# A change to a kernel

A Trainium2 kernel in raw Bass. Each change is traced through the code before it is run; then its result is given, and at the end why.

## The inputs

From the reference program:

~~~python
D_MODEL = 1024
BATCH = 1
SEQ = 256
DEPTH = 2
HEAD_DIM = 64
HGRN_WIDTH = D_MODEL // 4
HGRN_HEADS = HGRN_WIDTH // HEAD_DIM
HGRN_KEY_DIM = HEAD_DIM
HGRN_VAL_DIM = HEAD_DIM
HGRN_KEY_WIDTH = HGRN_HEADS * HGRN_KEY_DIM
HGRN_CHUNK = 64
ATTN_WIDTH = 3 * D_MODEL // 8
ATTN_HEADS = ATTN_WIDTH // HEAD_DIM
DILATED_PAIRS = ((128, 1), (512, 4), (2048, 16))
ATTN_BLOCK = 128
NUM_BUCKETS = 32
MAX_DISTANCE = 2048
SSM_WIDTH = D_MODEL - HGRN_WIDTH - ATTN_WIDTH
SSM_HEADS = SSM_WIDTH // HEAD_DIM
SSM_GROUPS = 2
SSM_STATE = 128
SSM_CONV = 4
SSM_CHUNK = 64
SSM_CONV_CH = SSM_WIDTH + 2 * SSM_GROUPS * SSM_STATE
MIX_WIDTH = HGRN_WIDTH + ATTN_WIDTH + SSM_WIDTH
IN_SIZES = (HGRN_KEY_WIDTH, HGRN_KEY_WIDTH, HGRN_WIDTH, HGRN_WIDTH, ATTN_WIDTH, ATTN_WIDTH, ATTN_WIDTH, SSM_WIDTH, SSM_CONV_CH, SSM_HEADS)
IN_COLS = 2 * HGRN_KEY_WIDTH + 2 * HGRN_WIDTH + 3 * ATTN_WIDTH + SSM_WIDTH + SSM_CONV_CH + SSM_HEADS
PEER_HEADS = 8
PEER_NKEYS = 128
PEER_DKEY = 128
def setup_inputs(seed=0):
    out = dict(first_inputs(seed))
    for name, value in second_inputs(seed + 1).items():
        if name != "x":
            out[name + "_2"] = value
    return out
def setup_inputs(seed=0):
    import zlib
    import numpy as np
    out = dict(_drawn_inputs(seed))
    spreads = {}
    factors = {'hgrn_norm_w': 6.446,
     'q_norm_w': 8.0,
     'k_norm_w': 8.0,
     'rel_bias': 3.554,
     'ssm_d': 5.503,
     'ssm_norm_w': 3.073,
     'ffn_norm_w': 8.0,
     'peer_w_query': 2.682,
     'peer_sub_keys': 2.692,
     'peer_down': 2.978,
     'peer_up': 2.681,
     'norm_mix_2': 4.598,
     'norm_ffn_2': 2.954,
     'norm_final_2': 8.21,
     'rg_conv_b_2': 3.059,
     'rg_b_a_2': 29.031,
     'rg_b_x_2': 22.028,
     'nsa_b_gate_2': 64.0,
     'nsa_pe_k_2': 64.0,
     'nsa_pe_v_2': 64.0}
    for name, (base, spread) in spreads.items():
        noise = np.random.default_rng([zlib.crc32(name.encode()), seed]).standard_normal(out[name].shape)
        drawn = base * np.exp(spread * noise) if base else spread * noise
        out[name] = jnp.asarray(drawn.astype(out[name].dtype))
    for name, factor in factors.items():
        out[name] = (out[name] * factor).astype(out[name].dtype)
    return out
~~~

## The kernel

This version passes the check below. Parts that the changes do not touch are left out, as marked.

~~~python
from contextlib import ExitStack
import numpy as np
import concourse.bass as bass
from concourse import mybir
F32 = mybir.dt.float32
U32 = mybir.dt.uint32
U8 = mybir.dt.uint8
ALU = mybir.AluOpType
ACT = mybir.ActivationFunctionType
AX = mybir.AxisListType
P = 128
T = 256
TT = T // P
D = 1024
# ... lines 15 to 27 left out
NKEYS = 128
# ... lines 29 to 42 left out
GT0, GT1, GT2 = 192, 160, 152
HALF = NKEYS // 2
GROUP = 4
GROUPS = DT_TOK // GROUP
TILES0, TILES1, TILES2 = 64, 32, 8
TILES = TILES0 + TILES1 + TILES2
GBUF = 4
CUT = tuple(HALF + 3 + 31 * n // 20 for n in range(GROUPS))
LATE_TILES = range(HALF, NKEYS, 2)
# ... lines 52 to 58 left out
LATE_ROWS_AT = 48
LATE_ROWS_PAIR = 70
PAIRS = NKEYS
# ... lines 62 to 69 left out
def group_of(j):
    return 0 if j < TILES0 else 1 if j < TILES0 + TILES1 else 2
# ... lines 72 to 93 left out
def program(nc, I, out):
    ctx = ExitStack()
    with ctx:
# ... lines 97 to 116 left out
        fold = sb("fold_parts", [P, 64 + 32 + 32])
# ... lines 118 to 122 left out
        bank = [ctx.enter_context(nc.psum_tensor(f"bank{i}", [P, 512], F32)) for i in range(8)]
# ... lines 124 to 181 left out
        at4 = Places(HALF * DT_TOK)
# ... lines 183 to 191 left out
        ACC, GX = at4(3, D), at4(2, D)
# ... lines 193 to 196 left out
        at4 = Places(NKEYS * DT_TOK + 2 * 2 * D)
        QT = at4(PH, T)
        at5 = Places(2 * TT * D)
        YG, RG_Y, XR, RG_R, RG_I, RG_T, RG_V, RG_A = (at5(KD, T) for _ in range(8))
        rt = at5(8, 8)
        at6 = Places(2 * TT * D)
        Q8 = at6(KD, T)
        KS = at6(NG, T)
        KW = at6(NG, NC + T + NC)
        VS = at6(2, TT, NG, HD + 1)
        GATE = at6(TT, 48)
        GV = at6(NH, 6)
        SB = at6(3, 798)
        CM = at6(2, 6, HD)
        PTN = at6(2, 1024)
        OA = at6(TT, D)
        HID = at6(2, 2, 30)
        CBIAS = at6(4)
        VC = at6(4, HD + 1)
        assert at5.at <= 24576 and at6.at <= 24576
        at6 = Places(24576)
        ZC = at6(2, 3, T)
        dcon = at6(798)
        valid = at6(TT)
        W2 = at6(2, HD)
        ncol = at6(16)
        nrow = at6(48 + D)
        scratch = ring[:, 2 * SLOT:3 * SLOT]
        IT = scratch[:, 0:3 * DT_TOK].rearrange("p (w t) -> p w t", t=DT_TOK)
        OH1 = scratch[:, 456:1992].rearrange("p (s t n) -> p s t n", s=3, n=P)
        OH2 = scratch[:, 1992:3528].rearrange("p (s t n) -> p s t n", s=3, n=P)
        LATE = scratch[:, 3528:3984].rearrange("p (s t) -> p s t", s=3)
        act_g = scratch[:, 768:1280].rearrange("p (s n) -> p s n", n=T)
        act_c = scratch[:, 1280:2304].rearrange("p (s n) -> p s n", n=T)
        SST = stat[:, 0:24]
        HST = stat[:, 160:184]
        YST = stat[:, 184:196]
        front_names = (
            "norm_squares norm_mean norm_root norm_scaled norm_turned norm_hidden "
            "proj_done proj_out_act proj_out_dve out_added "
            "toeplitz_loaded sel_loaded "
            "gate_exp forget_ready log_forget hgrn_taken ssm_taken mix_part level_exponent level_decay level_qk level_scores level_kept "
            "hgrn_product hgrn_mean hgrn_root hgrn_silu "
            "qk_mean qk_root qk_normed qk_turned qk_T att_scores att_negmax att_probs att_turned "
            "att_PT att_product "
            "conv_done xbc_act dt_bent dt_exp a_exp cum_done small_turned group_scores "
            "xs_turned xs_ready cum_rows decay_exponent decay_ready decayed_scores ssm_product z_silu ssm_mean ssm_root "
            "mix_turned mix_T key_scores scores_copied"
        ).split()
        stream_names = "step_loaded0 step_loaded1 step_loaded2 step_loaded3 step_used hidden_ready stream_added dve_chain".split()
        peer_names = (
            "gate_bent gate_exp_ready choice_ready choice_turned choice_T "
# ... lines 249 to 254 stand in the diff
            "cmp_hidden cmp_bias cmp_biased cmp_act cmp_out cmp_copied nsa_scores nsa_biased nsa_negmax nsa_probs "
            "nsa_turned nsa_PT nsa_product nsa_copied nsa_gates nsa_loaded final_out"
        ).split()
        names = front_names + stream_names + peer_names + mlp_names + late_names
        S = {n: ctx.enter_context(nc.semaphore(n)) for n in names}
        block_loaded = [ctx.enter_context(nc.semaphore(f"block_loaded{i}")) for i in range(SLOTS)]
        cols_loaded = ctx.enter_context(nc.semaphore("cols_loaded"))
        params_loaded = ctx.enter_context(nc.semaphore("params_loaded"))
        zeros_ready = ctx.enter_context(nc.semaphore("zeros_ready"))
        first_loaded = ctx.enter_context(nc.semaphore("first_loaded"))
        const_loaded = ctx.enter_context(nc.semaphore("const_loaded"))
        bias_product = ctx.enter_context(nc.semaphore("bias_product"))
        masks_ready = ctx.enter_context(nc.semaphore("masks_ready"))
        bounds_exp = ctx.enter_context(nc.semaphore("bounds_exp"))
        bounds_done = ctx.enter_context(nc.semaphore("bounds_done"))
        bias_ready = ctx.enter_context(nc.semaphore("bias_ready"))
        bias_stored = ctx.enter_context(nc.semaphore("bias_stored"))
        section_done = ctx.enter_context(nc.semaphore("section_done"))
        section_open = ctx.enter_context(nc.semaphore("section_open"))
        section_passed = ctx.enter_context(nc.semaphore("section_passed"))
        pack_moved = ctx.enter_context(nc.semaphore("pack_moved"))
        pair_loaded = [ctx.enter_context(nc.semaphore(f"pair_loaded{i}")) for i in range(GBUF)]
        out_stored = ctx.enter_context(nc.semaphore("out_stored"))
        toep_dram = nc.dram_tensor("distance_bias_scratch", (AH, 384), F32, kind="Internal").ap()
        block = ctx.enter_context(nc.Block())
        def section_end(eng, n):
            eng.drain().then_inc(section_done, 1)
            eng.wait_ge(section_open, n + 1)
            eng.sem_inc(section_passed, 1)
        @block.sync
        def _(sp):
            def block(n, b, load):
                s = slot_of(n, b)
                sp.dma_start(ring[:, s * SLOT:(s + 1) * SLOT], load(b)).then_inc(block_loaded[s], 16)
            def dense(n, load, loaded=SLOTS):
                for b in range(loaded, SECTION_BLOCKS[n]):
                    if b >= SLOTS:
                        sp.wait_ge(S["proj_done"], 2 * (b - SLOTS + 1) + 2 * (b == HYBRID_BLOCKS - 1))
                    block(n, b, load)
            def clear(group):
                for name in group:
                    sp.sem_clear(S[name])
            def mixer_loads():
                sp.dma_start(TOEP, bass.AP(tensor=toep_dram.tensor, offset=0, ap=[[1, P], [384, AH], [1, T]])).then_inc(
                    S["toeplitz_loaded"], 16)
                sp.dma_start(sel[0:SH, :, :], I["c_sel"]).then_inc(S["sel_loaded"], 16)
            def stream(n, steps, load, ahead=None):
                sp.wait_ge(S["proj_done"], 2 * SECTION_BLOCKS[n])
                for r in range(RING):
                    sp.dma_start(ring[:, r * 2048:(r + 1) * 2048], load(r)).then_inc(S[f"step_loaded{r}"], 16)
                if ahead:
                    sp.wait_ge(S["hidden_ready"], 1)
                    sp.wait_ge(S["hidden_act"], 1)
                    sp.wait_ge(S["hidden_gated"], 1)
                    clear(front_names)
                with sp.Fori(1, steps // RING) as it:
                    for r in range(RING):
                        sp.wait_ge(S["step_used"], it * RING + (r - RING + 1))
                        sp.dma_start(ring[:, r * 2048:(r + 1) * 2048], load(it * RING + r)).then_inc(
                            S[f"step_loaded{r}"], 16)
                if ahead:
                    for b in range(SLOTS):
                        sp.wait_ge(S["step_used"], steps - 2 if b == 0 else steps + 3)
                        block(n + 1, b, ahead)
            def peer(l, load, ahead):
                last_in_slot = {slot_of(l, b): b for b in range(HYBRID_BLOCKS)}
                for i in range(PAIRS):
                    r = buffer_of(l, i)
                    if i < RING:
                        sp.wait_ge(S["proj_done"], 2 * last_in_slot[r // 2] + 2)
                    elif i < PAIRS // 2 + RING:
                        sp.wait_ge(S["hidden_ready"], 2 * (i - RING + 1))
                    else:
                        sp.wait_ge(S["step_used"], i - RING + 1 - PAIRS // 2)
                    sp.dma_start(ring[:, r * 2048:(r + 1) * 2048], load(i)).then_inc(S[f"step_loaded{r}"], 16)
                    if i == PAIRS // 2 + 16:
                        sp.wait_ge(S["hidden_kept"], kept(NKEYS - 1))
                        sp.wait_ge(S["gated"], GROUPS)
# ... lines 333 to 338 stand in the diff
                    if b:
                        sp.wait_ge(S["step_used"], PAIRS // 2 - 4 + 2 * b)
                    block(l + 1, b, ahead)
            def section_clear(n, group):
                sp.wait_ge(section_done, n * 4 + 4)
                sp.sem_inc(section_passed, 1)
                clear(group)
                sp.drain().then_inc(section_open, 1)
            hybrid_block = [lambda b: I["dense_h"][0, b], lambda b: I["dense_h"][1, b]]
            sp.dma_start(X[:], I["x"].rearrange("b (t p) d -> p (b t) d", p=P)).then_inc(first_loaded, 16)
            sp.dma_start(ident[:], I["c_ident"]).then_inc(first_loaded, 16)
            block(0, 0, hybrid_block[0])
            for dst, name in ((lball, "lower_bounds_in"), (arena[:, 30300:31324].rearrange("p (l t) -> p l t", t=P), "c_masks"),
                              (causal, "c_causal"), (anti, "c_anti"), (iota, "c_iota")):
                sp.dma_start(dst[:], I[name]).then_inc(const_loaded, 16)
            sp.dma_start(arena[0:NUM_BUCKETS + 1, 31600:31600 + AH], I["rel_bias_aug"]).then_inc(const_loaded, 16)
            sp.dma_start(arena[0:NUM_BUCKETS + 1, 31700:31700 + 384], I["c_bucket"]).then_inc(const_loaded, 16)
            block(0, 1, hybrid_block[0])
            block(0, 2, hybrid_block[0])
            sp.wait_ge(bias_ready, 1)
            sp.dma_start(toep_dram, arena[0:AH, 32200:32200 + 384]).then_inc(bias_stored, 16)
            sp.wait_ge(bias_stored, 16)
            rg_block = lambda b: I["dense_rg"][b]
            nsa_block = lambda b: I["dense_nsa"][b]
# ... lines 363 to 369 stand in the diff
            section_clear(1, stream_names)
            for dst, name in ((ncol, "cols_nsa"), (nrow, "rows_nsa"), (ZC[:, :, 2, 0:32], "pe_nsa"), (W2[0:64], "w2_nsa"), (dcon, "c_distance"),
                              (valid, "c_valid")):
                src = I[name].partition_broadcast(P) if name == "rows_nsa" else I[name]
                sp.dma_start(dst, src).then_inc(S["nsa_loaded"], 16)
            dense(2, rg_block)
            stream(2, STEPS_MLP, lambda i: I["mlp"][0, i], nsa_block)
            section_clear(2, stream_names + mlp_names)
            dense(3, nsa_block)
            stream(3, STEPS_MLP, lambda i: I["mlp"][1, i])
            y = out["y"].rearrange("b (t p) d -> p (b t) d", p=P)
            for tt in range(TT):
                sp.wait_ge(S["final_out"], tt + 1)
                sp.dma_start(y[:, tt, :], XN[:, tt, :]).then_inc(out_stored, 16)
            sp.wait_ge(out_stored, 16 * TT)
        @block.tensor
        def _(pe):
            mm = nc.tensor.matmul
            section = [0]
            def turn(o, i, n=P):
                return nc.tensor.transpose(o, i, ident[0:n, 0:n])
            def norm(count):
                for _ in range(16):
                    mm(bank[1][:, 0:P], ident[:], ident[:], start=True, stop=True)
                for tt in range(TT):
                    pe.wait_ge(S["norm_scaled"], count * TT + tt + 1)
                    for kq in range(2):
                        for k in range(4):
                            last = turn(bank[tt * 2 + kq][:, k * P:(k + 1) * P],
                                        XN[:, tt, (kq * 4 + k) * P:(kq * 4 + k + 1) * P])
                        last.then_inc(S["norm_turned"], 1)
            def turn_rows(src, turned):
                for tt in range(TT):
                    for kq in range(2):
                        for k in range(4):
                            last = turn(bank[tt * 2 + kq][:, k * P:(k + 1) * P],
                                        src[:, tt, (kq * 4 + k) * P:(kq * 4 + k + 1) * P])
                        last.then_inc(turned, 1)
            def blk(b):
                s = slot_of(section[0], b)
                pe.wait_ge(block_loaded[s], 16 * loads_until(section[0], b))
                if b >= 2:
                    pe.wait_ge(S["proj_out_act"], b - 1)
                    pe.wait_ge(S["proj_out_dve"], b - 1)
                return ring[:, s * SLOT:(s + 1) * SLOT].rearrange("p (k n) -> p k n", k=KD)
            def rows(b, src, n=512, between={}):
                w = blk(b)
                for tt in range(TT):
                    for k in range(KD):
                        last = mm(bank[4 + 2 * (b % 2) + tt][:, 0:n], src[:, k, tt * P:(tt + 1) * P], w[:, k, 0:n],
                                  start=k == 0, stop=k == KD - 1)
                        if k < KD - 1 and (tt, k) in between:
# ... lines 422 to 442 left out
            def columns(b, tiles=4, small=0, between={}):
                w = blk(b)
                for j in range(tiles + bool(small)):
                    m = P if j < tiles else small
# ... lines 447 to 453 left out
            def stream(steps):
                outs = [bank[4 + o] for o in range(4)]
                def up(i, r):
# ... lines 457 to 460 left out
                    last.then_inc(S["hidden_ready"], 1)
# ... lines 462 to 484 left out
            def hybrid(l):
# ... lines 486 to 601 left out
                columns(2, tiles=3, small=SH, between={(1, 3): lambda: level(1), (2, 0): lambda: level(2), (2, 3): lambda: level(3),
# ... lines 603 to 679 left out
                pe.wait_ge(S["hidden_kept"], 2)
                for k in range(KD):
                    for rep in range(2):
                        mm(bank[4 + k // 4][64 * rep:64 * rep + 64, (k % 4) * P:(k % 4 + 1) * P], HT[:, k, GT0:T], ident[:],
                           start=True, stop=True)
                    for rep in range(4):
                        last = mm(bank[6 + k // 4][32 * rep:32 * rep + 32, (k % 4) * P:(k % 4 + 1) * P], HT[:, k, GT1:GT0], ident[:],
                                  start=True, stop=True)
                last.then_inc(S["pair_rows"], 1)
                peer(l)
            def peer(l):
                def hidden(s):
                    i, r = s // 2, buffer_of(l, s // 2)
                    pe.wait_ge(S[f"step_loaded{r}"], 16 * (i // RING + 1))
                    pe.wait_ge(S["hidden_kept"], kept(s - 3) if s >= 3 else 2)
                    w = ring[:, r * 2048 + (s % 2) * 1024:r * 2048 + (s % 2 + 1) * 1024]
                    for k in range(KD):
                        last = mm(bank[s % 3][:, 0:DT_TOK], w[:, k * P:(k + 1) * P], HT[:, k, 0:DT_TOK],
                                  start=k == 0, stop=k == KD - 1)
                    last.then_inc(S["hidden_ready"], 1)
                def gates(n):
                    pe.wait_ge(S["onehots_ready"], GROUP * (n + 1))
                    if n >= 5:
                        pe.wait_ge(S["gated"], n - 4)
                    for j in range(GROUP):
                        last = mm(bank[3 + n % 5][:, j * P:(j + 1) * P], OH1[:, n % 3, j, :], OH2[:, n % 3, j, :],
                                  start=True, stop=True)
                    last.then_inc(S["gates_product"], 1)
                def back(s):
                    i = NKEYS // 2 + s // 2
                    r = buffer_of(l, i)
                    pe.wait_ge(S[f"step_loaded{r}"], 16 * (i // RING + 1))
                    w = ring[:, r * 2048 + (s % 2) * 1024:r * 2048 + (s % 2 + 1) * 1024]
                    for k in range(KD):
                        last = mm(bank[4 + k // 2][:, (k % 2) * DT_TOK:(k % 2 + 1) * DT_TOK], w[:, k * P:(k + 1) * P], HACT[:, s, :],
                                  start=s == 0 and k % 2 == 0, stop=s == NKEYS - 1, skip_group_check=True)
                    if s % 2:
                        last.then_inc(S["step_used"], 1)
                    return last
                for s in range(CHOICE_AT):
                    hidden(s)
                pe.wait_ge(S["choice_ready"], 6)
                for w, src in enumerate((N1, N2, TS)):
                    turn(bank[3 + w][:, 0:P], src[:, 0, :, :].rearrange("p a b -> p (a b)"))
                    turn(bank[3 + w][:, P:DT_TOK], src[0:DT_TOK - P, 1, :, :].rearrange("p a b -> p (a b)"),
                         DT_TOK - P).then_inc(S["choice_turned"], 1)
                for s in range(CHOICE_AT, HALF):
                    hidden(s)
                for s in range(HALF, NKEYS):
                    hidden(s)
                    for n in range(GROUPS):
                        if CUT[n] == s:
                            gates(n)
                pe.wait_ge(S["gated"], GROUPS)
                pe.wait_ge(S["hidden_kept"], kept(CUT[-1] + 2))
                for s in range(NKEYS):
                    if s > CUT[0]:
                        pe.wait_ge(S["late_gated"], s - CUT[0])
                    back(s)
                    if s == LATE_ROWS_AT:
                        for k in range(KD):
# ... lines 741 to 746 stand in the diff
                            last = mm(bank[2 + q][:], pick8[0:TILES2, :], GX[0:TILES2, 0, q * 512:(q + 1) * 512], start=True, stop=True)
                        last.then_inc(S["pair_rows"], 1)
                pe.wait_ge(S["step_used"], PAIRS // 2)
# ... lines 750 to 756 stand in the diff
                for k in range(KD):
                    last = turn(bank[k // 4][:, (k % 4) * P:(k % 4 + 1) * P], OT[:, k, 0:P])
                last.then_inc(S["back_turned"], 1)
                for k in range(KD):
                    last = turn(bank[2 + k // 4][0:DT_TOK - P, (k % 4) * P:(k % 4 + 1) * P], OT[:, k, P:DT_TOK])
                last.then_inc(S["back_turned"], 1)
            for l in range(DEPTH):
                section[0] = l
                hybrid(l)
                section_end(pe, l)
            section[0] = DEPTH
            norm(0)
            pe.wait_ge(S["norm_hidden"], 4)
            for b in range(3):
                columns(b)
            w = blk(3)
            for n in range(4):
                pe.wait_ge(S["conv_done"], n + 1)
                for j in range(2):
                    c = 2 * n + j
                    if c >= 4:
                        pe.wait_ge(S["rg_gate_act"], 2 * (c - 3))
                    for g in range(2):
                        for k in range(2):
                            last = mm(bank[c % 4][:, g * T:(g + 1) * T],
                                      w[:, 2 * n + k, g * 256 + j * P:g * 256 + (j + 1) * P], XR[:, 2 * n + k, :],
                                      start=k == 0, stop=k == 1)
                    last.then_inc(S["rg_gates"], 1)
            pe.wait_ge(S["rg_gates"], KD)
            pe.sem_inc(S["proj_done"], 2)
            columns(4)
            out_halves(5, RG_Y, S["rg_state"])
            norm(1)
            pe.wait_ge(S["norm_hidden"], 8)
            stream(STEPS_MLP)
            section_end(pe, DEPTH)
            section[0] = DEPTH + 1
            norm(0)
            pe.wait_ge(S["norm_hidden"], 4)
            for b in range(3):
                columns(b)
            for b in (3, 4):
                w = blk(b)
                for tt in range(TT):
                    for k in range(KD):
                        mm(bank[b - 3][:, tt * 256:(tt + 1) * 256], HT[:, k, tt * P:(tt + 1) * P], w[:, k, 256:512],
                           start=k == 0, stop=k == KD - 1)
                for g in range(NG):
                    for half in range(2):
                        for k in range(KD):
                            last = mm(bank[4 + 2 * (b % 2) + g // 2][64 * half:64 * half + 64, (g % 2) * T:(g % 2 + 1) * T],
                                      w[:, k, g * HD:(g + 1) * HD], HT[:, k, :], start=k == 0, stop=k == KD - 1)
# ... lines 809 to 890 left out
        def _(pool):
            for l in range(DEPTH):
                pool.wait_ge(S["pack_ready"], 1)
                for h in range(2):
                    pool.dma_start(picked[64 * h:64 * h + 64, :, 0:TILES0],
                                   pack[GT0 - P:P, :, h * TILES0:(h + 1) * TILES0]).then_inc(pack_moved, 16)
                pool.wait_ge(pack_moved, 16 * (22 * l + 2))
                for j in range(TILES):
                    if j == GBUF:
                        for h in range(4):
                            pool.dma_start(picked[32 * h:32 * h + 32, :, TILES0:TILES0 + TILES1],
                                           pack[GT1 - P:GT0 - P, :, h * TILES1:(h + 1) * TILES1]).then_inc(pack_moved, 16)
                    if GBUF < j <= GBUF + 16:
                        h = j - GBUF - 1
                        pool.dma_start(picked[8 * h:8 * h + 8, :, TILES0 + TILES1:TILES],
                                       pack[GT2 - P:GT1 - P, :, h * TILES2:(h + 1) * TILES2]).then_inc(pack_moved, 16)
                    if j == TILES0:
                        pool.wait_ge(pack_moved, 16 * (22 * l + 22))
                    if j >= GBUF:
                        pool.wait_ge(S["pair_added"], j - GBUF + 1)
# ... lines 911 to 916 left out
        def _(act):
# ... lines 918 to 938 left out
            def hybrid(l):
# ... lines 940 to 1006 left out
                      bank[tt * 4 + m % 4][:].rearrange("p (h n) -> p h n", h=4), ACT.Copy).then_inc(S["scores_copied"], 1)
                act.wait_ge(S["scores_copied"], 8)
                act.sem_inc(S["hidden_kept"], 2)
                act.wait_ge(S["pair_rows"], 1)
                for q in range(4):
                    A(GX[:, q // 2, (q % 2) * 512:(q % 2 + 1) * 512], bank[4 + q][:], ACT.Copy).then_inc(S["pair_rows"], 1)
                def hidden(s):
                    g = gated_before(s)
                    act.wait_ge(S["hidden_ready"], s + 1)
                    if g:
                        if s - 3 > CUT[0]:
                            act.wait_ge(S["late_gated"], s - 3 - CUT[0])
                        A(LATE[:, s % 3, 0:g], bank[s % 3][:, 0:g], ACT.Gelu_apprx_tanh).then_inc(S["hidden_kept"], 1)
                    if g < DT_TOK:
                        A(HACT[:, s, g:DT_TOK], bank[s % 3][:, g:DT_TOK], ACT.Gelu_apprx_tanh).then_inc(S["hidden_kept"], 1)
                def gates_ahead(n):
                    act.wait_ge(S["gated"], n + 1)
                    A(HACT[:, CUT[n] + 1:NKEYS, GROUP * n:GROUP * (n + 1)],
                      bank[3 + n % 5][:].rearrange("p (t n) -> p n t", t=GROUP)[:, CUT[n] + 1:NKEYS, :], ACT.Copy).then_inc(
                          S["hidden_kept"], 1)
                def weigh_onehots(n):
                    act.wait_ge(S["onehots_equal"], 2 * (n + 1))
                    for j in range(GROUP):
                        A(OH2[:, n % 3, j, :], OH2[:, n % 3, j, :], ACT.Copy,
                          scale=IT[:, 2, GROUP * n + j:GROUP * n + j + 1]).then_inc(S["onehots_ready"], 1)
                def pair(j):
                    act.wait_ge(S["pair_dot"], j + 1)
                    u = j % 6
                    A(cpair[:, u:u + 1], adot[:, u:u + 1], ACT.Gelu_apprx_tanh).then_inc(S["pair_act"], 1)
                    act.wait_ge(S["pair_act"], j + 1)
                    A(cpair[:, u:u + 1], cpair[:, u:u + 1], ACT.Copy, scale=picked[:, 1, j:j + 1]).then_inc(S["pair_weight"], 1)
                j = 0
                for s in range(HALF):
                    if s in EXP_AT:
                        n = EXP_AT.index(s)
                        act.wait_ge(S["gate_bent"], n + 1)
                        A(CAND[:, ROUTE_ORDER[n], :, 0:16], TS[:, ROUTE_ORDER[n], :, :], ACT.Exp).then_inc(S["gate_exp_ready"], 1)
                    if s in EARLY_PAIR_AT:
                        pair(j)
                        j += 1
                    if s == CHOICE_AT:
                        for w in range(3):
                            act.wait_ge(S["choice_turned"], w + 1)
                            A(IT[:, w, :], bank[3 + w][:, 0:DT_TOK], ACT.Copy).then_inc(S["choice_T"], 1)
                    hidden(s)
                act.wait_ge(S["routing_done"], 1)
                for s in range(HALF, NKEYS):
                    hidden(s)
                    for n in range(GROUPS):
                        if CUT[n] == s - 1:
                            gates_ahead(n)
                    if s < HALF + 3:
                        weigh_onehots(s - HALF)
                    for n in range(3, GROUPS):
                        if CUT[n - 3] + 2 == s:
                            weigh_onehots(n)
                    if s < HALF + 2 or s - 2 in LATE_TILES:
                        pair(j)
                        j += 1
                while j < TILES:
                    if j == LATE_ROWS_PAIR:
                        act.wait_ge(S["pair_rows"], 6)
                        for q in range(2):
                            A(GX[0:TILES2, 0, q * 512:(q + 1) * 512], bank[2 + q][0:TILES2, :], ACT.Copy).then_inc(S["pair_rows"], 1)
                    if j == LATE_ROWS_PAIR + 14:
                        act.wait_ge(S["pair_rows"], 9)
                        for q in range(2):
                            A(GX[:, 0, q * 512:(q + 1) * 512], bank[2 + q][:], ACT.Copy).then_inc(S["pair_rows"], 1)
                    pair(j)
                    j += 1
                act.wait_ge(S["down_done"], 1)
                for q in range(2):
                    A(OT[:, 2 * q:2 * q + 2, :].rearrange("p a b -> p (a b)"), bank[4 + q][:, 0:2 * DT_TOK], ACT.Copy).then_inc(
                        S["down_copied"], 1)
            def stream_act(steps, func):
                with act.Fori(0, steps // RING) as it:
                    for r in range(RING):
                        act.wait_ge(S["hidden_ready"], it * RING + (r + 1))
                        A(act_g[:, r % 2, :], bank[r % 2][:, 0:T], func).then_inc(S["hidden_act"], 1)
            for l in range(DEPTH):
                hybrid(l)
                section_end(act, l)
            norm(0)
            act.wait_ge(S["dt_bent"], 1)
            A(rt[:, 1, :], rt[:, 0, :], ACT.Exp).then_inc(S["dt_exp"], 1)
            act.sem_inc(S["proj_out_act"], 2)
            def gelu_half(b, tiles):
                for half in range(2):
                    act.wait_ge(S["proj_done"], 2 * b + 1 + half)
                    last = A(YG[:, tiles + 2 * half:tiles + 2 * half + 2, :].rearrange("p a b -> p (a b)"),
                             bank[4 + 2 * (b % 2) + half][:], ACT.Gelu_apprx_tanh)
                last.then_inc(S["proj_out_act"], 1)
            gelu_half(2, 0)
            act.wait_ge(S["rg_half"], 1)
            for c in range(KD):
                act.wait_ge(S["rg_gates"], c + 1)
                for g, dst in enumerate((RG_R, RG_I)):
                    A(dst[:, c, :], bank[c % 4][:, g * T:(g + 1) * T], ACT.Sigmoid,
                      bias=rcol[:, 56 + 8 * g + c:57 + 8 * g + c]).then_inc(S["rg_gate_act"], 1)
                act.wait_ge(S["rg_gate_act"], 2 * c + 2)
                A(RG_T[:, c, :], RG_R[:, c, :], ACT.Tanh, scale=rt[:, 7, c:c + 1]).then_inc(S["rg_tanh"], 1)
            act.sem_inc(S["proj_out_act"], 1)
            for q in range(2):
                act.wait_ge(S["rg_root_in"], q + 1)
                A(RG_V[:, 4 * q:4 * q + 4, :], RG_V[:, 4 * q:4 * q + 4, :], ACT.Sqrt).then_inc(S["rg_root"], 1)
            gelu_half(4, 4)
            norm_added()
            stream_act(STEPS_MLP, ACT.Relu)
            section_end(act, DEPTH)
            norm(0)
            for b in range(2):
                out_half(b, Q8[:, 4 * b:4 * b + 2, :].rearrange("p a b -> p (a b)"), scale=HD ** -0.5)
# ... lines 1119 to 1156 left out
        def _(dve):
# ... lines 1158 to 1212 left out
            def hybrid(l):
# ... lines 1214 to 1217 left out
                if l == 0:
# ... lines 1219 to 1233 left out
                    V.tensor_tensor(fold[:, 0:64], ident[:, 0:64], ident[:, 64:P], ALU.add).then_inc(bounds_done, 1)
                    dve.wait_ge(bounds_done, 7)
                    V.tensor_tensor(fold[:, 64:96], fold[:, 0:32], fold[:, 32:64], ALU.add).then_inc(bounds_done, 1)
                    V.memset(fold[:, 96:128], 0.0).then_inc(bounds_done, 1)
# ... lines 1238 to 1240 left out
                    V.tensor_reduce(fold[:, 120:128], ident[:].rearrange("p (a b) -> p b a", b=8), AX.X, ALU.add).then_inc(bounds_done, 1)
# ... lines 1242 to 1264 left out
                for lv in range(8):
                    if lv < 7:
# ... lines 1267 to 1270 left out
                        split = v[:, :, 0, b - 1:b]
                        if lv < 6:
                            add(V.tensor_tensor(e[:, :, 1, :], v[:, :, 1, :], bc(split, [P, n, b]), ALU.subtract))
                        else:
                            add(V.tensor_copy(e[:, :, 1, :], v[:, :, 1, :]))
                        add(V.tensor_tensor(e[:, :, 0, :], bc(split, [P, n, b]), v[:, :, 0, :], ALU.subtract))
# ... lines 1277 to 1463 left out
                def dot(j):
                    n = len(range(j % GBUF, TILES, GBUF)) * l
                    dve.wait_ge(pair_loaded[j % GBUF], 16 * (n + j // GBUF + 1))
                    if j == TILES0 + TILES1:
                        dve.wait_ge(S["pair_rows"], 11)
# ... lines 1469 to 1471 left out
                def weigh(j):
                    dve.wait_ge(S["pair_weight"], j + 1)
                    rows, c = PAIR[:, j % GBUF, D:2 * D], cpair[:, j % 6:j % 6 + 1]
                    acc = ACC[:, group_of(j), :]
                    if j in (0, TILES0, TILES0 + TILES1):
                        V.tensor_scalar(acc, rows, c, None, ALU.mult).then_inc(S["pair_added"], 1)
                    else:
                        dve.wait_ge(S["pair_added"], j)
                        V.scalar_tensor_tensor(acc, rows, c, acc, ALU.mult, ALU.add).then_inc(S["pair_added"], 1)
                j = 0
                def tiles(count):
                    nonlocal j
                    for _ in range(count):
                        dot(j)
                        if j:
                            weigh(j - 1)
                        j += 1
                def route(a, tile):
# ... lines 1490 to 1537 left out
                    V.tensor_tensor(TS[:, a], TS[:, a], bc(top.unsqueeze(2), [P, PH, 16]), ALU.subtract).then_inc(S["gate_bent"], 1)
# ... lines 1539 to 1553 left out
                    add(V.scalar_tensor_tensor(PBF[:, a], N1[:, a], -4.0, PBF[:, a], ALU.mult, ALU.add))
                    add(V.tensor_tensor(PAF[:, a], PAF[:, a], N1[:, a], ALU.add))
                    sync()
                    iv = I16F[:, a, :, :].rearrange("p (h c) k -> p h c k", c=2)
                    for c, (pf, n) in enumerate(((PAF, N1), (PBF, N2))):
                        link(V.tensor_tensor(EQ[a], bc(iota[:, 0:16].unsqueeze(1).unsqueeze(1), [P, PH, 16, 16]),
                                             bc(pf[:, a].unsqueeze(3), [P, PH, 16, 16]), ALU.is_equal))
                        link(V.tensor_tensor(EQ[a], EQ[a], bc(iv[:, :, c, :].unsqueeze(2), [P, PH, 16, 16]), ALU.mult))
                        done = 3 * ROUTE_ORDER.index(a) + c + 1
                        V.tensor_reduce(n[:, a], EQ[a], AX.X, ALU.add).then_inc(S["choice_ready"], 1)
                        dve.wait_ge(S["choice_ready"], done)
                    dve.wait_ge(S["gate_exp_ready"], ROUTE_ORDER.index(a) + 1)
                    ge = CAND[:, a, :, 0:16]
                    link(V.tensor_reduce(top, ge, AX.X, ALU.add))
                    link(V.reciprocal(share, top))
                    V.tensor_tensor(TS[:, a], ge, bc(share.unsqueeze(2), [P, PH, 16]), ALU.mult).then_inc(S["choice_ready"], 1)
                    dve.wait_ge(S["choice_ready"], 3 * ROUTE_ORDER.index(a) + 3)
                dve.wait_ge(S["scores_copied"], 4)
                route(1, lambda: None)
                link(V.scalar_tensor_tensor(pack[:, 1, :], N1[:, 1, :, :].rearrange("p a b -> p (a b)"), float(NKEYS),
                                            N2[:, 1, :, :].rearrange("p a b -> p (a b)"), ALU.mult, ALU.add))
                link(V.tensor_scalar(pack[:, 0, :].bitcast(U32), pack[:, 1, :], pcol[:, COLS - 1:COLS], None, ALU.add))
                link(V.tensor_copy(pack[:, 1, :], TS[:, 1, :, :].rearrange("p a b -> p (a b)")))
                dve.sem_inc(S["pack_ready"], 1)
                dve.wait_ge(S["scores_copied"], 8)
                dve.wait_ge(S["pair_rows"], 5)
                spots = iter(ROUTE_TILES)
                route(0, lambda: tiles(next(spots)))
                tiles(3)
                dve.wait_ge(S["choice_T"], 3)
                dve.sem_inc(S["routing_done"], 1)
                def onehots(n):
                    if n >= 3:
                        dve.wait_ge(S["gates_product"], n - 2)
                    it = IT[:, :, GROUP * n:GROUP * (n + 1)].unsqueeze(3)
                    V.tensor_tensor(OH1[:, n % 3, :, :], bc(iota[:].unsqueeze(1), [P, GROUP, P]), bc(it[:, 0], [P, GROUP, P]),
                                    ALU.is_equal).then_inc(S["onehots_equal"], 1)
                    V.tensor_tensor(OH2[:, n % 3, :, :], bc(iota[:].unsqueeze(1), [P, GROUP, P]), bc(it[:, 1], [P, GROUP, P]),
                                    ALU.is_equal).then_inc(S["onehots_equal"], 1)
                def keep(n):
                    c = CUT[n] + 1
                    dve.wait_ge(S["gates_product"], n + 1)
                    dve.wait_ge(S["hidden_kept"], kept(CUT[n]))
                    h = HACT[:, 0:c, GROUP * n:GROUP * (n + 1)]
                    V.tensor_tensor(h, h, bank[3 + n % 5][:].rearrange("p (t n) -> p n t", t=GROUP)[:, 0:c, :], ALU.mult).then_inc(
                        S["gated"], 1)
                def late(s):
                    g = gated_before(s)
                    dve.wait_ge(S["hidden_kept"], put_by(s))
                    V.tensor_tensor(HACT[:, s, 0:g], LATE[:, s % 3, 0:g], HACT[:, s, 0:g], ALU.mult).then_inc(S["late_gated"], 1)
                onehots(0)
                tiles(1)
# ... lines 1606 to 1612 stand in the diff
                    for n in range(GROUPS):
                        if CUT[n] == s:
                            keep(n)
                            if n + 3 < GROUPS:
                                onehots(n + 3)
                    if s in LATE_TILES:
                        tiles(1)
                tiles(TILES - j)
                weigh(TILES - 1)
                dve.wait_ge(S["down_done"], 1)
                for q in range(2, 4):
                    V.tensor_copy(OT[:, 2 * q:2 * q + 2, :].rearrange("p a b -> p (a b)"), bank[4 + q][:, 0:2 * DT_TOK]).then_inc(
                        S["down_copied"], 1)
                for tt in range(TT):
                    dve.wait_ge(S["back_turned"], tt + 1)
                    for q in range(2):
                        V.tensor_tensor(X[:, tt, q * 512:(q + 1) * 512], X[:, tt, q * 512:(q + 1) * 512], bank[2 * tt + q][:],
                                        ALU.add).then_inc(S["stream_added"], 1)
            def stream_dve(steps, gated):
                with dve.Fori(0, steps // RING) as it:
                    for r in range(RING):
                        dve.wait_ge(S["hidden_act"], it * RING + (r + 1))
                        g = act_g[:, r % 2, :]
                        V.tensor_tensor(act_c[:, r, :], g, WT[:, bass.ds(it * RING + r, 1), :].rearrange("p a b -> p (a b)") if gated else g,
                                        ALU.mult).then_inc(S["hidden_gated"], 1)
                for o in range(4):
                    dve.wait_ge(S["step_used"], steps + o)
                    tt, c0 = o // 2, (o % 2) * 512
                    V.tensor_tensor(X[:, tt, c0:c0 + 512], X[:, tt, c0:c0 + 512], bank[4 + o][:], ALU.add).then_inc(
                        S["stream_added"], 1)
            for l in range(DEPTH):
                chain.n = 0
                hybrid(l)
                section_end(dve, l)
            chain.n = 0
            lam = rcol[:, 72:80]
            link(V.tensor_scalar(rt[:, 2, :], lam, -1.0, None, ALU.mult))
            V.tensor_tensor(rt[:, 0, :], lam, rt[:, 2, :], ALU.min).then_inc(S["dt_bent"], 1)
            norm(0, rcol[:, 0:8])
            rw = rcol[:, 16:48].rearrange("p (c j) -> p c j", j=4)
            for n in range(4):
                b, half = n // 2, n % 2
                dve.wait_ge(S["proj_done"], n + 1)
                xb = bank[4 + 2 * b + half][:].rearrange("p (c t) -> p c t", c=2)
                for c in range(2):
                    k = 2 * n + c
                    add(V.tensor_scalar(XR[:, k, :], xb[:, c, :], rw[:, k, 3:4], rcol[:, 48 + k:49 + k], ALU.mult, ALU.add))
                sync()
                for j in (1, 2, 3):
                    for c in range(2):
                        k = 2 * n + c
                        add(V.scalar_tensor_tensor(XR[:, k, j:T], xb[:, c, 0:T - j], rw[:, k, 3 - j:4 - j], XR[:, k, j:T],
# ... lines 1665 to 1881 left out
~~~

## The check

Each version is built for the chip and then run in the instruction-level simulator with its race detector on. The run must end, and the outputs must be finite and agree with the reference within bounds. A version can fail by a data race, a semaphore race, a deadlock, NaN or inf, wrong values, a read of memory that it has not written, or a refusal by the build. The simulator fills memory that was never written with NaN and refuses most reads of bytes that still belong to an earlier tile.

## Change 1, to the kernel above

~~~diff
--- before.py
+++ after.py
@@ -249,6 +249,10 @@
             "onehots_equal onehots_ready gates_product hidden_kept gated late_gated routing_done pack_ready "
             "pair_dot pair_act pair_weight pair_added pair_rows down_done down_copied back_turned"
         ).split()
+        routing_names = (
+            "gate_bent gate_exp_ready choice_ready choice_turned choice_T onehots_equal onehots_ready gates_product hidden_kept "
+            "routing_done pack_ready hidden_ready"
+        ).split()
         mlp_names = "hidden_act hidden_gated".split()
         late_names = (
             "rg_gates rg_gate_act rg_half rg_tanh rg_root_in rg_root rg_state "
@@ -333,6 +337,10 @@
                         clear(front_names[:len(front_names) // 2])
                     if i == PAIRS // 2 + 20:
                         clear(front_names[len(front_names) // 2:])
+                    if i == PAIRS // 2 + 48:
+                        sp.wait_ge(S["pair_rows"], 11)
+                        sp.wait_ge(S["pair_added"], LATE_ROWS_PAIR + 16)
+                        clear(routing_names)
                 sp.wait_ge(S["late_gated"], NKEYS - 1 - CUT[0])
                 sp.wait_ge(S["pair_added"], TILES - GBUF)
                 for b in range(SLOTS):
@@ -363,7 +371,7 @@
             mixer_loads()
             dense(0, hybrid_block[0])
             peer(0, lambda i: I["experts"][0, i], hybrid_block[1])
-            section_clear(0, stream_names + peer_names)
+            section_clear(0, [n for n in stream_names + peer_names if n not in routing_names])
             mixer_loads()
             dense(1, hybrid_block[1])
             peer(1, lambda i: I["experts"][1, i], rg_block)
@@ -741,6 +749,11 @@
                             last = mm(bank[2 + k // 4][0:TILES2, (k % 4) * P:(k % 4 + 1) * P], HT[:, k, GT2:GT1], ident[:],
                                       start=True, stop=True)
                         last.then_inc(S["pair_rows"], 1)
+                    if s == LATE_ROWS_AT + 60:
+                        pe.wait_ge(S["pair_rows"], 11)
+                        pe.wait_ge(S["pair_added"], TILES0)
+                        for q in range(2):
+                            mm(bank[2 + q][GT0 - P:P, :], fold[:, 0:64], ACC[:, 0, q * 512:(q + 1) * 512], start=True, stop=True)
                     if s == LATE_ROWS_AT + 24:
                         pe.wait_ge(S["pair_rows"], 8)
                         for q in range(2):
@@ -750,7 +763,6 @@
                 pe.sem_inc(S["down_done"], 1)
                 pe.wait_ge(S["pair_added"], TILES)
                 for q in range(2):
-                    mm(bank[2 + q][GT0 - P:P, :], fold[:, 0:64], ACC[:, 0, q * 512:(q + 1) * 512], start=True, stop=True)
                     mm(bank[2 + q][GT1 - P:GT0 - P, :], fold[:, 64:96], ACC[:, 1, q * 512:(q + 1) * 512], start=True, stop=True)
                     mm(bank[2 + q][0:GT1 - P, :], fold[:, 96:128], ACC[:, 2, q * 512:(q + 1) * 512], start=True, stop=True)
                 pe.wait_ge(S["down_copied"], 4)
@@ -1606,7 +1618,6 @@
                 onehots(1)
                 tiles(1)
                 onehots(2)
-                tiles(2)
                 for s in range(HALF, NKEYS):
                     if s > CUT[0]:
                         late(s)
~~~

### Trace

1. The diff, hunk by hunk.
 - `routing_names`: twelve existing semaphores named again; nothing allocated.
 - SP `peer`, at `i == PAIRS // 2 + 48` = 112: waits `pair_rows` 11 and `pair_added` 86, then clears the twelve.
 - `section_clear(0, ...)`: leaves the twelve out.
 - PE `peer`, at `s == LATE_ROWS_AT + 60` = 108: waits `pair_rows` 11 and `pair_added` 64, then two matmuls from `fold[:, 0:64]` and ACC group 0 into partitions 64:128 of banks 2 and 3.
 - PE tail: the same two matmuls removed.
 - DVE: `tiles(2)` between `onehots(2)` and the `for s in range(HALF, NKEYS)` loop removed.

2. The new PE matmuls. ACC group 0 is written by `weigh(0)` to `weigh(63)`, each incrementing `pair_added`, so 64 covers `weigh(63)`. Banks 2 and 3 were last used for `pick8` rows at s = 72; ACT copies them out. `pair_rows` counts 1 (PE), 5 (ACT, four copies), 6 (PE at s = 48), 8 (ACT), 9 (PE at s = 72), 11 (ACT). The wait for 11 therefore covers the last read. `back` writes banks 4 to 7 only. The later matmuls write partitions 32:64 and 0:32, in other quadrants; the Trainium skill's PSUM page gives the `first_mm` zero region as the bank times the quadrants written, so the early result keeps its data and bits. This closes.

3. Can SP's new waits stop PE? SP at i = 112 waits for `pair_rows` 11, which needs PE past s = 72, and `pair_added` 86. PE reaches s = 97 on steps already issued (experts up to i = 112). ACT needs PE only at s = 48 and s = 72 for its row copies. Pool's loads depend on `pair_added` alone from tile 4 on, plus its own `pack_moved`. No cycle closes through this wait.

4. The clear itself: might some engine still wait on a cleared name? The candidate is DVE `late(s)`, which waits `hidden_kept` at `put_by(s)` up to s = 127. SP's wait for 86 additions covers it if tile 86 is reached after the DVE loop. With R the sum of `ROUTE_TILES`, the loop now ends at j = R + 5 + 32 = R + 37, so R below about 49 suffices. The value of R is left out. PE's last `hidden_kept` wait precedes `back(0)`, and `step_used` 45 was already needed. This stays open only as to R.

5. The removed `tiles(2)`. Each call does `dot(j)` (increments `pair_dot`) and `weigh(j - 1)`, which waits `pair_weight` at j. ACT's `pair(j)` waits `pair_dot` at j + 1 and later increments `pair_weight`. Both queues are in order, so the schedules on ACT and DVE must interleave. Let E be the number of ACT pairs in `s < HALF` (`EARLY_PAIR_AT`, left out).

6. ACT after `routing_done`, by hand.
 - s = 64: `hidden(64)`, `weigh_onehots(0)`, `pair(E)`.
 - s = 65: `hidden(65)`, `weigh_onehots(1)`, `pair(E+1)`.
 - s = 66: `hidden(66)`, `weigh_onehots(2)`, `pair(E+2)`, since 64 is in `LATE_TILES`.
 - s = 67: `hidden(67)`; 65 is not in `LATE_TILES`, no pair.
 - s = 68: `hidden(68)`, then `gates_ahead(0)`, since `CUT[0]` = 67; it waits `gated` 1. Only after that `pair(E+3)`.

7. DVE before the change. `route(0, ...)` leaves j = R. `tiles(3)` does dots R to R+2; the two `tiles(1)` do R+3 and R+4; `tiles(2)` does R+5 and R+6. In the loop, s = 64 does `dot(R+7)` and `weigh(R+6)`; s = 66 does `dot(R+8)` and `weigh(R+7)`. At s = 67 comes `keep(0)`, the first increment of `gated`.

8. What does this say about E? The old `weigh(R+7)` at s = 66 needs `pair_weight` R+8. Before `gates_ahead(0)` ACT has supplied E+3 at most, and `gates_ahead(0)` needs `keep(0)`, which stands behind that weigh. The kernel before the change passes, so E + 3 ≥ R + 8, thus E ≥ R + 5. The unseen constants are bounded by printed lines. An upper bound follows too: `pair(E+2)` at s = 66 needs `dot(E+2)` at or before R+8, so E ≤ R + 6.

9. DVE after the change. Dots before the loop end at R+4. s = 64 does `dot(R+5)` and `weigh(R+4)`; s = 65 does nothing; s = 66 does `dot(R+6)` and `weigh(R+5)`; s = 67 does `keep(0)`. So `pair_dot` stands at R+7 when DVE reaches `keep(0)`. The next dot, R+7, comes at s = 68, behind it.

10. ACT meanwhile. For E = R+5: `pair(R+5)` at s = 64 passes on `dot(R+5)`; `pair(R+6)` at s = 65 passes on `dot(R+6)`; `pair(R+7)` at s = 66 waits `pair_dot` R+8, one more than the value reached. For E = R+6 it stops one pair sooner, at s = 65. Either way ACT does not reach `hidden(67)`.

11. Can `keep(0)` proceed without ACT's `hidden(67)`? It waits `S["hidden_kept"]` at `kept(CUT[0])` = `kept(67)`, and it multiplies `HACT[:, 0:c]` with c = 68, row 67 included. The body of `kept` is left out, but PE uses `kept(s - 3)` as the release of the bank that `hidden(s - 3)` was read from, so it counts ACT's copies through its argument. Step 67's copy is needed, and ACT issues it only after the stuck pair.

12. Is there another supplier? `pair_dot` comes from DVE's `dot` only and `hidden_kept` from ACT only (after its `sem_inc` of 2). PE cannot help: `gates(0)` after `hidden(67)` may complete, yet `keep(0)` still wants ACT's copy. SP clears nothing before i = 80, where it waits for all `gated`. The cycle is ACT `pair(E+2)` or earlier → DVE `dot` at s = 68 → DVE `keep(0)` → ACT `hidden(67)` → ACT `pair`.

13. Ranking. The cycle is met in layer 0 near s = 66, long before SP's new clear at i = 112 or PE's moved matmuls at s = 108, and it does not depend on timing. The open question about the clear lies behind it. The forecast is a deadlock between ACT and DVE.

Verdict before the run: it deadlocks (chance of passing: 4 in 100).

### Result

The version deadlocked.

~~~text
DeadlockException: Deadlock detected!
simulate(): machine quiescent with 56 timeline(s) still parked — deadlock:
  core 0 I-10918: parked on SemWait { wait: SyncWait { sync_type: semaphore, id: 181, ant_name: Some("pair_dot"), wait_mode: sem_ge_imm, wait_value: Some(16), wait_reg: None }, receive_overhead_ns: 8 }
  core 0 I-14231: parked on SemWait { wait: SyncWait { sync_type: semaphore, id: 176, ant_name: Some("hidden_kept"), wait_mode: sem_ge_imm, wait_value: Some(70), wait_reg: None }, receive_overhead_ns: 7 }
[cut]
~~~

## Trying a fix

Steps 9 to 12 found this. The `pair_dot` 16 line is ACT's `pair(15)`, so R = 8; the `hidden_kept` 70 line is DVE's `keep(0)`. The list is cut. ACT must run two pairs fewer before `hidden(67)`; dropping its two extra pairs keeps the change.

~~~diff
--- before.py
+++ after.py
@@ -1073,5 +1073,5 @@
                         if CUT[n - 3] + 2 == s:
                             weigh_onehots(n)
-                    if s < HALF + 2 or s - 2 in LATE_TILES:
+                    if s - 2 in LATE_TILES:
                         pair(j)
                         j += 1
~~~

With E = 13 or 14, ACT's pair at s = 66 is 13 or 14, and its dot stands before `keep(0)`. Both schedules shift by two tiles, so their old phase returns, and ACT's final `while` takes the remaining pairs. R = 8 ends the DVE loop at j = 45, so 86 additions cover every `late`. The remaining risk is the new clear or the moved matmuls, which no run has reached yet; their counts appear to close. Chance of passing: 84 in 100.

The patched version passed the check.

The run confirms that the reordered schedule ends and passes with the early clear and the moved matmuls in it; neither hunk was tested alone, and the patched version was not run on a chip. The patch cures the fault and keeps every hunk; ACT runs two pairs fewer inside its `s` loop and makes them up in its final `while`. "ACT must run two pairs fewer" is exact for E = 14; for E = 13, dropping one lets ACT reach `hidden(67)`. E rests on the left-out `EARLY_PAIR_AT`.

## Why change 1 failed

The deciding rule comes from the code: the program orders of two engines must interleave with the waits between them. Before the change, `tiles(2)` ran two dots in front of the loop, so `dot(15)` came at s = 64. Without it `dot(15)` comes at s = 68, behind `keep(0)`, while ACT's order puts `pair(15)` ahead of the `hidden(67)` that `keep(0)` needs. The same in-order streams on a chip would wait for ever too (not run): the Trainium skill calls the ScalarE and VectorE queues strict FIFO and lists unsatisfiable waits as a hang cause.

The trace in hindsight. The forecast of a deadlock was right, and steps 8 to 12 decided it and hold. Steps 7 to 10 rested on the left-out `ROUTE_TILES` and `EARLY_PAIR_AT`; the printed count fixes R at 8, and step 8's bounds then leave E at 13 or 14. Step 11's reading of the left-out `kept` agrees with 70 = 2 + 68, the `sem_inc` plus the copies for s = 0 to 67. Step 4's doubt closes for `late`: R = 8 puts DVE at j = 45 after its loop, far below the 86 additions that SP waits for. The early clear and the moved `fold` matmuls stand in the patched version, which passed.

To carry over. When calls are removed from or moved in one engine's unrolled schedule, count its signals up to each wait on a partner engine and compare them with those the partner needs before it can satisfy that wait. Where they fall short, the two deadlock until the signals, the wait or the partner's matching calls are placed so that the orders interleave again.
